# A change to a kernel

A Trainium2 kernel in raw Bass. Each change is traced through the code before it is run; then its result is given, and at the end why.

## The inputs

From the reference program:

~~~python
D_MODEL = 1024
BATCH = 1
SEQ = 256
DEPTH = 2
EPS = 1e-6
MLA_HEADS = 8
MLA_Q_LORA = 256
MLA_KV_LORA = 128
MLA_NOPE = 128
MLA_ROPE = 64
MLA_V = 128
MLA_QK = MLA_NOPE + MLA_ROPE
MLA_IN = MLA_Q_LORA + MLA_KV_LORA + MLA_ROPE
ROPE_THETA = 10000.0
Q_BLOCK = 128
MLSTM_HEADS = 8
MLSTM_V = D_MODEL // MLSTM_HEADS
MLSTM_QK = MLSTM_V // 2
MLSTM_QK_TOT = MLSTM_HEADS * MLSTM_QK
MLSTM_V_TOT = MLSTM_HEADS * MLSTM_V
MLSTM_IN = 2 * MLSTM_QK_TOT + MLSTM_V_TOT + D_MODEL + 2 * MLSTM_HEADS
MLSTM_CHUNK = 64
CONV_W = 4
GATE_CAP = 15.0
D_FF = 7 * D_MODEL // 2
N_EXPERTS = 8
TOP_K = 2
N_EVEN = (DEPTH + 1) // 2
N_ODD = DEPTH // 2
GRID_W = 64
HEAD_DIM = 64
ATT_Q_HEADS = 8
ATT_KV_HEADS = 2
ATT_Q_W = ATT_Q_HEADS * HEAD_DIM
ATT_KV_W = ATT_KV_HEADS * HEAD_DIM
HY_WIDTH = 512
HY_ORDER = 2
HY_BANDS = 16
HY_EMB = 1 + 2 * HY_BANDS
HY_FFN = 64
HY_FAST_DECAY = 0.3
HY_SLOW_DECAY = 1.5
HY_TARGET = 1e-2
GLA_HEADS = 4
GLA_DK = 64
GLA_DV = 128
GLA_RANK = 16
GLA_NORMALIZER = 16.0
def setup_inputs(seed=0):
    out = dict(first_inputs(seed))
    for name, value in second_inputs(seed + 1).items():
        if name != "x":
            out[name + "_2"] = value
    return out
def setup_inputs(seed=0):
    import zlib
    import numpy as np
    out = dict(_drawn_inputs(seed))
    spreads = {}
    factors = {'ln_mix_2': 2.943,
     'attn_qnorm_2': 8.0,
     'attn_knorm_2': 8.0,
     'hy_b1_2': 4.5,
     'hy_b2_2': 3.09,
     'hy_b3_2': 2.774,
     'hy_freq_2': 7.449,
     'gla_b_lr_2': 2.712,
     'gla_onorm_2': 6.929,
     'ln_x_2': 8.0,
     'ln_mem_2': 8.0,
     'x_qnorm_2': 8.0,
     'x_knorm_2': 8.0,
     'ln_mlp_2': 3.54}
    for name, (base, spread) in spreads.items():
        noise = np.random.default_rng([zlib.crc32(name.encode()), seed]).standard_normal(out[name].shape)
        drawn = base * np.exp(spread * noise) if base else spread * noise
        out[name] = jnp.asarray(drawn.astype(out[name].dtype))
    for name, factor in factors.items():
        out[name] = (out[name] * factor).astype(out[name].dtype)
    return out
~~~

## The kernel

This version passes the check below. Parts that the changes do not touch are left out, as marked.

~~~python
import math
from contextlib import ExitStack, contextmanager
import numpy as np
import concourse.bass as bass
from concourse import mybir
F32 = mybir.dt.float32
BF16 = mybir.dt.bfloat16
F32R = mybir.dt.float32r
I32 = mybir.dt.int32
U32 = mybir.dt.uint32
ALU = mybir.AluOpType
ACT = mybir.ActivationFunctionType
AX = mybir.AxisListType
P = 128
T = 256
TT = T // P
D = 1024
KD = D // P
EPS = 1e-6
NSLOT = 6
# ... lines 21 to 23 left out
UNIT = 256
# ... lines 25 to 76 left out
    return c
# ... lines 78 to 91 stand in the diff
        return c.enter_context(nc.sbuf_tensor(f"{name}_{nc.next_id()}", shape, dt))
    class Steps:
        def __init__(self, engine, sem):
            self.engine, self.sem, self.n = engine, sem, 0
# ... lines 96 to 101 left out
    with ctx:
        ctx.enter_context(nc.allow_non_contiguous_dma(reason="small vectors"))
        ps = ctx.enter_context(nc.psum_tensor("ps", [P, 8, 512], F32))
        slots = sb(ctx, "slots", [P, NSLOT, 2048])
        w_hi = sb(ctx, "w_hi", [P, 2, 2048], F32R)
        w_lo = sb(ctx, "w_lo", [P, 2, 2048], F32R)
        res = sb(ctx, "res", [P, KD, T])
        hn = sb(ctx, "hn", [P, KD, T])
        K = {}
        ALWAYS = ("eye", "blocks64", "rot32", "rot16", "twice0", "twice1", "causal_add", "keep_st", "gla_keep", "inv_freq")
        for name in ALWAYS:
            K[name] = sb(ctx, name, list(CONST[name].shape))
        def constant(c, *names):
            for name in names:
                K[name] = sb(c, name, list(CONST[name].shape))
            return [(K[n][:, :], A["c_" + n]) for n in names]
        ones = sb(ctx, "ones", [P, P])
        zeros = sb(ctx, "zeros", [P, 512], BF16)
        eye = K["eye"]
# ... lines 121 to 126 stand in the diff
                    for dst, src in pairs[0::2]:
                        sp.dma_start(dst, src).then_inc(landed, 16)
                    sp.wait_ge(landed, 16 * len(pairs))
                @block.scalar
# ... lines 131 to 143 stand in the diff
            for u in units:
                if not any(u[0] is s for s in srcs):
# ... lines 146 to 153 stand in the diff
                    w = units[j][1]
                    return min(P, w.shape[0]), max(1, w.shape[0] // P), w.shape[1]
                def view(tensor, k, j):
                    rows, kt, cols = shape(j)
# ... lines 158 to 164 stand in the diff
                                sp.wait_ge(products_done, j - NSLOT + 1)
                        sp.dma_start(view(slots, j % NSLOT, j), units[j][1].rearrange("(k p) n -> p k n", p=shape(j)[0])).then_inc(landed[j % NSLOT], 16)
                @block.tensor
                def _(pe):
                    for j, (src, w, kind, _, _) in enumerate(units):
                        if j >= NB:
                            e = units[j - NB][3]
                            pe.wait_ge(act_emptied if e == "act" else dve_emptied, by[e].index(j - NB) + 1)
                        if index[j] not in index[:j]:
                            pe.wait_ge(src_lo_done, index[j] + 1)
# ... lines 175 to 177 left out
                        rows, kt, cols = shape(j)
# ... lines 179 to 190 left out
                        else:
                            for m in range(TT):
                                for k in range(kt):
                                    for i, (ww, xx) in enumerate(three):
                                        mm = pe.matmul(b[:, m * cols:(m + 1) * cols], xx[0:rows, k, m * P:(m + 1) * P], ww[:, k, :],
                                                       start=(k == 0 and i == 0), stop=(k == kt - 1 and i == 2))
# ... lines 197 to 203 stand in the diff
                    else:
                        engine.wait_ge(hi_done, j + 1)
                        engine.tensor_tensor(view(w_lo, j % 2, j), view(slots, j % NSLOT, j), view(w_hi, j % 2, j).bitcast(F32), ALU.subtract).then_inc(lo_done, 1)
                def run(engine, e, emptied, first):
                    done = 0
# ... lines 209 to 217 left out
                def _(act):
                    run(act, "act", act_emptied,
                        lambda i: act.activation(pairs[i][0][:, :, :], whole[i], ACT.Copy).then_inc(src_hi_done, 1))
                @block.vector
                def _(dve):
                    def lo(i):
# ... lines 224 to 229 stand in the diff
                src = b[0:rows, 0:size]
# ... lines 231 to 241 left out
        def fm_units(src, w, dst, first="act"):
            order = ["act", "dve"] if first == "act" else ["dve", "act"]
            u = []
            for i, c in enumerate(range(0, w.shape[1], UNIT)):
                cols = min(UNIT, w.shape[1] - c)
                d = dst[:, c // P:(c + cols) // P, :] if cols >= P else dst[0:cols, c // P, :]
                u.append((src, w[:, c:c + cols], "fm", order[i % 2], copy_to(d)))
# ... lines 249 to 292 stand in the diff
                        dve.wait_ge(inverted, i + 1)
                        for g, tiles in enumerate(groups):
# ... lines 295 to 302 stand in the diff
                def _(pe):
                    for g, (srcs, dst) in enumerate(items):
                        if g >= 8:
                            pe.wait_ge(act_out if g % 2 == 0 else dve_out, (g - 8) // 2 + 1)
# ... lines 307 to 314 left out
                def _(act):
                    for g in range(0, len(items), 2):
                        act.wait_ge(turned, g + 1)
                        dst, b = outs(g)
                        act.activation(dst, b, ACT.Copy).then_inc(act_out, 1)
                @block.vector
                def _(dve):
                    for g in range(1, len(items), 2):
                        dve.wait_ge(turned, g + 1)
                        dst, b = outs(g)
# ... lines 325 to 348 stand in the diff
                def _(pe):
                    for i, (m, src, dst) in enumerate(pairs):
                        pe.matmul(bank(i)[:, 0:T], m, src, start=True, stop=True).then_inc(made, 1)
                @block.vector
                def _(dve):
# ... lines 354 to 364 stand in the diff
                pt = work[:, 5 * T:7 * T].rearrange("p (b k n) -> p b k n", b=2, k=TT)
# ... lines 366 to 435 left out
                def _(act):
# ... lines 437 to 463 left out
                            out(j - 2)
# ... lines 465 to 470 stand in the diff
            W = 256 if G else 512
            ND = W // 256
            NCH = width // W
            SL = 2 + ND
# ... lines 475 to 487 stand in the diff
                    xh, xl = sb(c, "x_hi", [P, KD, NT * P], F32R), sb(c, "x_lo", [P, KD, NT * P], F32R)
# ... lines 489 to 534 left out
                    def _(sp):
                        def body(j):
                            e = sp.value_load(jobs[0:1, bass.ds(j, 1)], min_val=0, max_val=NE - 1) if routed else None
                            def own(w):
                                return w[:, bass.ds(e, 1)].rearrange("p e k n -> p (e k) n") if routed else w
# ... lines 540 to 545 stand in the diff
                                    if G:
                                        sp.dma_start(t[:, :, 0:W], gw[:, k0:k0 + KH, bass.ds(chunk * W, W)]).then_inc(landed[slot], 16)
                                        sp.dma_start(t[:, :, W:2 * W], uw[:, k0:k0 + KH, bass.ds(chunk * W, W)]).then_inc(landed[slot], 16)
# ... lines 549 to 551 left out
                            def down_(a, q, chunk, parity):
                                for d in range(ND):
                                    slot = (q + d) % NS
# ... lines 555 to 633 left out
                    def _(act):
                        def source(n):
                            for g in range(2):
                                if routed:
                                    act.wait_ge(gathered, 2 * n + g + 1)
                                    act.activation(flat(xh[:, 4 * g:4 * g + 4, :]), bank(2 + g), ACT.Copy).then_inc(src_hi_done, 1)
# ... lines 640 to 647 stand in the diff
                                act.wait_ge(pair_free, slab(a1, q1) + 1 + R)
                                for tt in range(NT):
                                    act.activation(sg[:, tt, :], first_bank(tt, parity)[:, 0:W], ACT.Silu if G else ACT.Relu).then_inc(activated, 1)
                            def turned_out(a, parity):
                                for tt in range(NT):
# ... lines 653 to 662 stand in the diff
                                for d in range(ND):
# ... lines 664 to 745 left out
                        def _(dve):
                            for g in range(KD // 2):
                                dve.wait_ge(turned, g + 1)
                                dve.tensor_tensor(flat(res[:, 2 * g:2 * g + 2, :]), flat(res[:, 2 * g:2 * g + 2, :]), bank(g), ALU.add).then_inc(added, 1)
        def dump(name, ap):
            if dbg is None or name not in dbg:
                return
            with stage("saved") as (block, saved):
                @block.sync
                def _(sp):
                    sp.dma_start(dbg[name], ap).then_inc(saved, 16)
                    sp.wait_ge(saved, 16)
        def column(ap):
            return ap.rearrange("(k p) -> p k", p=P)
        with stage("set") as (block, set_):
            @block.gpsimd
# ... lines 762 to 785 stand in the diff
                ang, nn, rr = sb(c2, "ang", [P, 2, T]), sb(c2, "turns", [P, 2, T]), sb(c2, "reduced", [P, 2, T])
                posf = sb(c2, "posf", [P, T])
                with stage("step", "sined") as (block, step, sined):
# ... lines 789 to 796 left out
                    def _(act):
# ... lines 798 to 810 stand in the diff
                qr = sb(c1, "q_rope", [P, 4, T])
                kn = sb(c1, "k_nope", [P, 8, T])
                kr = sb(c1, "k_rope", [P, 1, T])
# ... lines 814 to 816 left out
                un = []
# ... lines 818 to 825 left out
                for h in range(8):
# ... lines 827 to 860 stand in the diff
            raw = sb(c, "qk_raw", [P, 8, 3 + T])
# ... lines 862 to 867 left out
                def _(pool):
                    pool.memset(raw[:, :, 0:3], 0.0).then_inc(padded, 1)
            un = []
# ... lines 871 to 874 left out
            for k in range(4):
                def gate_out(engine, b, k=k):
                    return nc.scalar.activation(flat(og[:, 2 * k:2 * k + 2, :]), b, ACT.Sigmoid)
# ... lines 878 to 883 stand in the diff
            B_neg, u, M, em = (sb(c, n, [8, T]) for n in ("B_neg", "u", "M", "em"))
# ... lines 885 to 979 left out
                def _(dve):
                    dve.tensor_tensor(flat(hh[:, :, :]), flat(hh[:, :, :]), flat(og[:, :, :]), ALU.mult).then_inc(gated, 1)
# ... lines 982 to 986 left out
        with ExitStack() as c:
# ... lines 988 to 992 left out
            htm_hi, htm_lo = sb(c, "h_hi", [P, TT, D], F32R), sb(c, "h_lo", [P, TT, D], F32R)
# ... lines 994 to 1000 stand in the diff
                    @block.scalar
                    def _(act):
                        act.activation(htm_hi[:, :, :], htm, ACT.Copy).then_inc(hi, 1)
                    @block.vector
                    def _(dve):
                        dve.wait_ge(hi, 1)
                        dve.tensor_tensor(flat(htm_lo[:, :, :]), flat(htm), flat(htm_hi[:, :, :]).bitcast(F32), ALU.subtract).then_inc(lo, 1)
# ... lines 1008 to 1014 left out
                    def _(pool):
                        pool.iota(number[:, :], [[1, NE]], base=0, channel_multiplier=0, allow_small_or_imprecise_dtypes=True).then_inc(numbered, 1)
                        pool.iota(row_number[:, :], [[1, CAP]], base=0, channel_multiplier=0, allow_small_or_imprecise_dtypes=True).then_inc(numbered, 1)
                        pool.iota(col_number[:, :], [[0, 1]], base=0, channel_multiplier=1, allow_small_or_imprecise_dtypes=True).then_inc(numbered, 1)
# ... lines 1019 to 1077 left out
                    def _(act):
                        act.wait_ge(differed, 2)
                        act.activation(gg[:, :, 1:2], gg[:, :, 0:1], ACT.Exp).then_inc(expd, 1)
# ... lines 1081 to 1100 left out
                def _(sp):
                    sp.dma_start(mem_dram, flat(memT[:, :, :])).then_inc(stored, 16)
                    sp.wait_ge(stored, 16)
        def layer(L):
            def of(name):
                ap = A[name][bass.ds(L, 1)]
                n = len(ap.shape)
                return ap.rearrange({2: "a k -> (a k)", 3: "a k n -> (a k) n", 4: "a b k n -> (a b) k n"}[n])
            with ExitStack() as c:
# ... lines 1110 to 1121 left out
                    def _(pool):
                        pool.memset(wlr[:, :, :], 0.0).then_inc(cleared, 1)
                load([(G["ln_mix"][:, :], column(of("ln_mix_2"))), (G["onorm"][:, :], column(of("gla_onorm_2"))),
# ... lines 1125 to 1128 left out
                      (hb[:, 0:1], of("hy_b1_2").rearrange("(p a) -> p a", a=1)), (hb[:, 1:2], of("hy_b2_2").rearrange("(p a) -> p a", a=1)),
# ... lines 1130 to 1136 stand in the diff
                    hc = sb(c1, "hy_convolved", [P, 12, T])
                    with ExitStack() as c2:
# ... lines 1139 to 1142 left out
                        with ExitStack() as c3:
                            aq, ak, av = sb(c3, "aq", [P, 4, T]), sb(c3, "ak", [P, 1, T]), sb(c3, "av", [P, TT, P])
                            with stage("padded") as (block, padded):
                                @block.gpsimd
                                def _(pool):
                                    pool.memset(hy[:, :, 0:1], 0.0).then_inc(padded, 1)
                                    pool.memset(hy[:, :, T + 1:T + 2], 0.0).then_inc(padded, 1)
# ... lines 1150 to 1165 left out
                            for n in range(12):
# ... lines 1167 to 1178 stand in the diff
                            for h in range(8):
# ... lines 1180 to 1200 left out
                un = []
                for b, (src, wn) in enumerate(((oa, "w_br_attn_2"), (oh_, "w_br_hyena_2"), (og, "w_br_gla_2"))):
                    wb = of(wn)
                    for n in range(4):
# ... lines 1205 to 1219 stand in the diff
            with ExitStack() as c:
                for n, name, k in (("ln_x", "ln_x_2", 8), ("ln_mem", "ln_mem_2", 8), ("x_qnorm", "x_qnorm_2", 2), ("x_knorm", "x_knorm_2", 2), ("ln_mlp", "ln_mlp_2", 8)):
                    G[n] = sb(c, n, [P, k])
                with ExitStack() as c1:
# ... lines 1224 to 1244 stand in the diff
                return
            with stage("saved") as (block, saved):
                @block.sync
                def _(sp):
                    sp.dma_start(dbg[name + "0"], ap[:, :, :]).then_inc(saved, 16)
                    sp.wait_ge(saved, 16)
# ... lines 1251 to 1264 left out
                    def _(pe):
                        for t in range(4):
                            pe.matmul(bank(t)[:, 0:T], wlr[:, t // 2, t % 2 * P:(t % 2 + 1) * P], lr[:, :], start=True, stop=True).then_inc(made, 1)
# ... lines 1268 to 1411 left out
                    def _(act):
                        for j, (h, tt) in enumerate(U):
                            act.wait_ge(summed, j + 1)
                            act.activation(o[:, h, tt * P:(tt + 1) * P], bank(3 + j % 3)[:, 0:P], ACT.Copy).then_inc(outed, 1)
# ... lines 1416 to 1418 left out
                    def _(dve):
                        dve.tensor_tensor(flat(og[:, :, :]), flat(og[:, :, :]), flat(o[:, :, :]), ALU.mult).then_inc(gated, 1)
# ... lines 1421 to 1434 left out
                        def _(pool):
                            pool.memset(h2[64:65, :], 1.0).then_inc(one, 1)
                        @block.tensor
                        def _(pe):
                            pe.matmul(bank(0)[0:64, 0:T], w1[:, :], K["hy_pos"][:, :], start=True, stop=True).then_inc(made, 1)
                            pe.wait_ge(sined, 1)
                            pe.matmul(bank(1)[0:64, 0:T], w2[:, :], h2[0:64, :], start=True, stop=True).then_inc(made, 1)
# ... lines 1442 to 1560 left out
                def _(sp):
                    sp.dma_start(out[0].rearrange("(t p) d -> p t d", p=P), y[:, :, :]).then_inc(stored, 16)
                    sp.wait_ge(stored, 16)
# ... lines 1564 to 1567 left out
    c1 = float(np.float32(6.28125))
    c2 = float(np.float32(two_pi - c1))
    c2 = float(np.float32(np.round(c2 * 2 ** 20) / 2 ** 20))
    c3 = two_pi - c1 - c2
# ... lines 1572 to 1581 left out
    arrays, A = {}, {}
# ... lines 1583 to 1585 left out
        A[name] = nc.dram_tensor(f"in_{name}_dram", a.shape, mybir.dt.from_np(a.dtype), kind="ExternalInput").ap()
# ... lines 1587 to 1590 left out
~~~

## The check

Each version is built for the chip and then run in the instruction-level simulator with its race detector on. The run must end, and the outputs must be finite and agree with the reference within bounds. A version can fail by a data race, a semaphore race, a deadlock, NaN or inf, wrong values, a read of memory that it has not written, or a refusal by the build. The simulator fills memory that was never written with NaN and refuses most reads of bytes that still belong to an earlier tile. The race detector takes semaphore waits and drains, with what follows from them, as order. Queue order serves between TensorE's matmuls and transposes, except in the row-tile case below; on another engine it does not order a compute instruction's write after an earlier compute instruction's read, whatever the distance. It also counts as data races, when nothing orders them, two engines on one PSUM bank and 32-partition quadrant, reads included; two matmuls from different row tiles of one tiling mode into one bank and quadrant; and two Pool instructions in which different Q7 cores both read or both write the same 16 partitions, the cores being counted from each operand's start partition. A wait on an engine's compute instruction covers its earlier compute instructions. Most reads of SBUF or PSUM bytes last written under another tensor's name are refused, padding included.

## Change 1, to the kernel above

~~~diff
--- before.py
+++ after.py
@@ -78,14 +78,19 @@
 CONST = constants()
 def program(nc, A, out, dbg=None, stop=None):
     ctx = ExitStack()
-    SEM0 = 120
+    AHEAD0 = 120
+    SEM0 = AHEAD0 + NSLOT
     engines = list(nc.engines.keys())
+    ahead_landed = [nc.alloc_semaphore(name=f"ahead_landed{k}", num=AHEAD0 + k) for k in range(NSLOT)]
+    brought = nc.alloc_semaphore(name="brought", num=AHEAD0 - 1)
+    fetched = [0]
+    pending = []
     @contextmanager
-    def stage(*names):
+    def stage(*names, first_cleared=None):
         sems = [nc.alloc_semaphore(name=f"{n}_{nc.next_id()}", num=SEM0 + k) for k, n in enumerate(names)]
         with nc.Block() as block:
             yield (block, *sems)
-        nc.multi_engine_barrier(engines, sems_to_clear=range(SEM0, SEM0 + len(names)))
+        nc.multi_engine_barrier(engines, sems_to_clear=range(first_cleared or SEM0, SEM0 + len(names)))
         for s in sems:
             nc.release_semaphore(s)
     def sb(c, name, shape, dt=F32):
@@ -121,6 +126,8 @@
         def bank(b):
             return ps[:, b, :]
         def load(pairs):
+            pairs = list(pairs) + pending
+            pending.clear()
             with stage("landed") as (block, landed):
                 @block.sync
                 def _(sp):
@@ -131,13 +138,40 @@
                 def _(act):
                     for dst, src in pairs[1::2]:
                         act.dma_start(dst, src).then_inc(landed, 16)
+        def load_later(pairs):
+            pending.extend(pairs)
+        def bring_pending(block):
+            pairs = list(pending)
+            pending.clear()
+            if pairs:
+                @block.gpsimd
+                def _(pool):
+                    for dst, src in pairs:
+                        pool.dma_start(dst, src).then_inc(brought, 16)
+                    pool.wait_ge(brought, 16 * len(pairs))
+        def slab_view(slot, w):
+            rows, kt, cols = min(P, w.shape[0]), max(1, w.shape[0] // P), w.shape[1]
+            return slots[0:rows, slot, 0:kt * cols].rearrange("p (k n) -> p k n", k=kt)
+        def unit_slabs(units, count):
+            return [(slab_view(j, u[1]), [(slab_view(j, u[1]), u[1].rearrange("(k p) n -> p k n", p=min(P, u[1].shape[0])))])
+                    for j, u in enumerate(units[:count])]
+        def fetch_ahead(block, slabs):
+            fetched[0] = len(slabs)
+            if slabs:
+                @block.sync
+                def _(sp):
+                    for k, (_, transfers) in enumerate(slabs):
+                        for dst, src in transfers:
+                            sp.dma_start(dst, src).then_inc(ahead_landed[k], 16)
         def split_source(c, srcs, name):
             pairs = []
             for s in srcs:
                 pairs.append((sb(c, name + "_hi", list(s.shape), F32R), sb(c, name + "_lo", list(s.shape), F32R)))
             return pairs
-        def linear(units):
+        def linear(units, after=None):
             n = len(units)
+            here = fetched[0]
+            fetched[0] = 0
             NB = 8
             by = {e: [j for j, u in enumerate(units) if u[3] == e] for e in ("act", "dve")}
             srcs, index = [], []
@@ -146,8 +180,9 @@
                     srcs.append(u[0])
                 index.append(next(i for i, s in enumerate(srcs) if s is u[0]))
             with ExitStack() as c, stage(*[f"landed{s}" for s in range(NSLOT)], "products_done", "act_emptied", "dve_emptied",
-                                         "src_hi_done", "src_lo_done", "hi_done", "lo_done") as (block, *sems):
+                                         "src_hi_done", "src_lo_done", "hi_done", "lo_done", first_cleared=brought.num) as (block, *sems):
                 landed, (products_done, act_emptied, dve_emptied, src_hi_done, src_lo_done, hi_done, lo_done) = sems[:NSLOT], sems[NSLOT:]
+                bring_pending(block)
                 pairs = split_source(c, srcs, "x")
                 whole = [s[:, :, :] for s in srcs]
                 def shape(j):
@@ -158,7 +193,7 @@
                     return tensor[0:rows, k, 0:kt * cols].rearrange("p (k n) -> p k n", k=kt)
                 @block.sync
                 def _(sp):
-                    for j in range(n):
+                    for j in range(here, n):
                         if j >= NSLOT:
                             sp.wait_ge(lo_done, j - NSLOT + 1)
                             if shape(j - NSLOT)[2] < P:
@@ -197,7 +232,10 @@
                         mm.then_inc(products_done, 1)
                 def split(engine, j, e):
                     if e == "act":
-                        engine.wait_ge(landed[j % NSLOT], 16 * (j // NSLOT + 1))
+                        if j < here:
+                            engine.wait_ge(ahead_landed[j], 16)
+                        else:
+                            engine.wait_ge(landed[j % NSLOT], 16 * (j // NSLOT + (j % NSLOT >= here)))
                         if j >= 2:
                             engine.wait_ge(products_done, j - 1)
                         engine.activation(view(w_hi, j % 2, j), view(slots, j % NSLOT, j), ACT.Copy).then_inc(hi_done, 1)
@@ -224,6 +262,8 @@
                         dve.wait_ge(src_hi_done, i + 1)
                         dve.tensor_tensor(pairs[i][1][:, :, :], whole[i], pairs[i][0][:, :, :].bitcast(F32), ALU.subtract).then_inc(src_lo_done, 1)
                     run(dve, "dve", dve_emptied, lo)
+                    if after:
+                        after(dve, len(by["dve"]), dve_emptied)
         def copy_to(dst):
             rows, size = dst.shape[0], int(np.prod(dst.shape[1:]))
             def f(engine, b):
@@ -249,44 +289,70 @@
             return u
         def residual_units(src, w):
             return [(src, w[:, c:c + UNIT], "fm", "dve", add_to(res[:, c // P:c // P + 2, :])) for c in range(0, D, UNIT)]
-        def rmsnorm(parts):
-            with ExitStack() as c, stage("squared", "summed", "shifted", "rooted", "inverted", "scaled") as \
-                    (block, squared, summed, shifted, rooted, inverted, scaled):
+        def rmsnorm(parts, ahead=()):
+            with ExitStack() as c, stage("squared", "dve_squared", "halved", "summed", "shifted", "rooted", "inverted", "scaled") as \
+                    (block, squared, dve_squared, halved, summed, shifted, rooted, inverted, scaled):
+                bring_pending(block)
+                fetch_ahead(block, ahead)
                 sq, ms, rs = [], [], []
                 for i, (src, groups, mat, width, gain, dst) in enumerate(parts):
-                    sq.append(slots[:, i, 0:src.shape[1] * T].rearrange("p (k n) -> p k n", n=T))
-                    ms.append(slots[:, 4 + i, 0:len(groups) * T].rearrange("p (k n) -> p k n", n=T))
+                    sq.append(slots[:, NSLOT - 1 - i, 0:src.shape[1] * T].rearrange("p (k n) -> p k n", n=T))
+                    ms.append(slots[:, NSLOT - 1 - len(parts) - i, 0:len(groups) * T].rearrange("p (k n) -> p k n", n=T))
                     rs.append(ms[i])
+                assert len(ahead) <= NSLOT - 2 * len(parts)
                 nb = 0
                 area = []
                 for part in parts:
                     g = len(part[1])
                     area.append(ps[:, nb:nb + (g + 1) // 2, :].rearrange("p b n -> p (b n)"))
                     nb += (g + 1) // 2
+                whole = [len(part[1]) == 1 and len(part[1][0]) == KD for part in parts]
+                HALF, QUARTER = KD // 2, KD // 4
+                summed_tiles = [[list(range(HALF))] if w else part[1] for w, part in zip(whole, parts)]
                 @block.scalar
                 def _(act):
                     for i, (src, groups, mat, width, gain, dst) in enumerate(parts):
-                        act.activation(sq[i], src, ACT.Square).then_inc(squared, 1)
+                        if whole[i]:
+                            for k in (0, QUARTER):
+                                act.activation(sq[i][:, k:k + QUARTER, :], src[:, k:k + QUARTER, :], ACT.Square).then_inc(squared, 1)
+                        else:
+                            act.activation(sq[i], src, ACT.Square).then_inc(squared, 2)
                     for i in range(len(parts)):
                         act.wait_ge(shifted, i + 1)
                         act.activation(ms[i], ms[i], ACT.Sqrt).then_inc(rooted, 1)
                 @block.tensor
                 def _(pe):
+                    n = 0
                     for i, (src, groups, mat, width, gain, dst) in enumerate(parts):
-                        pe.wait_ge(squared, i + 1)
-                        for g, tiles in enumerate(groups):
+                        if not whole[i]:
+                            pe.wait_ge(squared, 2 * i + 2)
+                        for g, tiles in enumerate(summed_tiles[i]):
                             for k in tiles:
+                                if whole[i] and k % QUARTER == 0:
+                                    n += 1
+                                    pe.wait_ge(halved, n)
                                 mm = pe.matmul(area[i][:, g * T:(g + 1) * T], mat[:, :], sq[i][:, k, :],
                                                start=(k == tiles[0]), stop=(k == tiles[-1]))
                         mm.then_inc(summed, 1)
                 @block.vector
                 def _(dve):
+                    n = 0
+                    for i, (src, groups, mat, width, gain, dst) in enumerate(parts):
+                        if whole[i]:
+                            for k in (0, QUARTER):
+                                own = slice(HALF + k, HALF + k + QUARTER)
+                                dve.tensor_tensor(sq[i][:, own, :], src[:, own, :], src[:, own, :], ALU.mult).then_inc(dve_squared, 1)
+                            for k in (0, QUARTER):
+                                n += 1
+                                dve.wait_ge(dve_squared, n)
+                                dve.wait_ge(squared, 2 * i + k // QUARTER + 1)
+                                dve.tensor_tensor(sq[i][:, k:k + QUARTER, :], sq[i][:, k:k + QUARTER, :],
+                                                  sq[i][:, HALF + k:HALF + k + QUARTER, :], ALU.add).then_inc(halved, 1)
                     for i, (src, groups, mat, width, gain, dst) in enumerate(parts):
                         g = len(groups)
                         dve.wait_ge(summed, i + 1)
                         dve.tensor_scalar(flat(ms[i]), area[i][:, 0:g * T], 1.0 / width, EPS,
                                           ALU.mult, ALU.add).then_inc(shifted, 1)
-                    done = 0
                     for i, (src, groups, mat, width, gain, dst) in enumerate(parts):
                         dve.wait_ge(rooted, i + 1)
                         dve.reciprocal(rs[i], ms[i]).then_inc(inverted, 1)
@@ -295,8 +361,8 @@
                             for k in tiles:
                                 dve.scalar_tensor_tensor(out=dst[:, k, :], in0=src[:, k, :], scalar=gain(k), in1=rs[i][:, g, :],
                                                          op0=ALU.mult, op1=ALU.mult).then_inc(scaled, 1)
-        def norm_model(src, gain, dst):
-            rmsnorm([(src[:, :, :], [list(range(KD))], ones, D, lambda k: gain[:, k:k + 1], dst)])
+        def norm_model(src, gain, dst, ahead=()):
+            rmsnorm([(src[:, :, :], [list(range(KD))], ones, D, lambda k: gain[:, k:k + 1], dst)], ahead)
         def transposes(items):
             with stage("turned", "act_out", "dve_out") as (block, turned, act_out, dve_out):
                 @block.tensor
@@ -325,24 +391,26 @@
                         dve.tensor_copy(dst, b).then_inc(dve_out, 1)
         def flat(x):
             return x.rearrange("p a n -> p (a n)")
-        def rotate(src, n, rot, cos, sin):
+        def rotate(items, rot, cos, sin):
+            tiles = [src[:, k, :] for src, n in items for k in range(n)]
+            n = len(tiles)
             with ExitStack() as c, stage("swapped", "sine_part", "cos_part", "turned") as (block, swapped, sine_part, cos_part, turned):
                 t1 = slots[:, 5, 0:n * T].rearrange("p (k n) -> p k n", n=T)
                 @block.tensor
                 def _(pe):
                     for k in range(n):
-                        pe.matmul(bank(k)[:, 0:T], rot[:, :], src[:, k, :], start=True, stop=True).then_inc(swapped, 1)
+                        pe.matmul(bank(k)[:, 0:T], rot[:, :], tiles[k], start=True, stop=True).then_inc(swapped, 1)
                 @block.vector
                 def _(dve):
                     for k in range(n):
                         dve.wait_ge(swapped, k + 1)
                         dve.tensor_tensor(t1[:, k, :], bank(k)[:, 0:T], sin, ALU.mult).then_inc(sine_part, 1)
                     for k in range(n):
-                        dve.tensor_tensor(src[:, k, :], src[:, k, :], cos, ALU.mult).then_inc(cos_part, 1)
+                        dve.tensor_tensor(tiles[k], tiles[k], cos, ALU.mult).then_inc(cos_part, 1)
                     for k in range(n):
                         dve.wait_ge(sine_part, k + 1)
                         dve.wait_ge(cos_part, k + 1)
-                        dve.tensor_tensor(src[:, k, :], src[:, k, :], t1[:, k, :], ALU.add).then_inc(turned, 1)
+                        dve.tensor_tensor(tiles[k], tiles[k], t1[:, k, :], ALU.add).then_inc(turned, 1)
         def spread(pairs):
             with stage("made", "out") as (block, made, outed):
                 @block.tensor
@@ -354,11 +422,12 @@
                     for i, (m, src, dst) in enumerate(pairs):
                         dve.wait_ge(made, i + 1)
                         dve.tensor_copy(dst, bank(i)[:, 0:T]).then_inc(outed, 1)
-        def attention(heads, scale, causal):
+        def attention(heads, scale, causal, ahead=()):
             U = [(h, q) for h in range(len(heads)) for q in range(TT)]
             with ExitStack() as c, stage("scored", "masked", "topped", "biased", "expd", "inverted", "weighted", "turned",
                                          "keys_first", "mixed", "out") as \
                     (block, scored, masked, topped, biased, expd, inverted, weighted, turned, keys_first, mixed, outed):
+                fetch_ahead(block, ahead)
                 work = slots[:, 5, :]
                 s = work[:, 0:2 * T].rearrange("p (b n) -> p b n", b=2)
                 pr = work[:, 2 * T:5 * T].rearrange("p (b n) -> p b n", b=3)
@@ -465,6 +534,18 @@
                     turn(len(U) - 1)
                     out(len(U) - 2)
                     out(len(U) - 1)
+        def mlp_slabs(gate, up, width):
+            W, KH = (256 if gate is not None else 512), KD // 2
+            slabs = []
+            for h in range(2):
+                t = slots[:, h, :].rearrange("p (k n) -> p k n", k=KH)
+                k0 = h * KH
+                if gate is not None:
+                    transfers = [(t[:, :, 0:W], gate[:, k0:k0 + KH, 0:W]), (t[:, :, W:2 * W], up[:, k0:k0 + KH, 0:W])]
+                else:
+                    transfers = [(t[:, kk:kk + 2, :], up[:, k0 + kk:k0 + kk + 2, 0:W]) for kk in (0, 2)]
+                slabs.append((t, transfers))
+            return slabs
         def mlp(src, gate, up, down, width, routed=None):
             G = gate is not None
             NT = 1 if routed else TT
@@ -475,13 +556,16 @@
             NS = 6 if G else 4
             R = 3 if routed else 2
             KH = KD // 2
+            here = fetched[0]
+            fetched[0] = 0
             PAIRS = NCH // 2
             SLABS = NCH * SL
             with ExitStack() as outer_scope:
                 y = sb(outer_scope, "y", [P, NT, D])
                 with ExitStack() as c, stage(*[f"landed{s}" for s in range(NS)], "pair_free", "hi_done", "lo_done",
                                              "src_hi_done", "src_lo_done", "activated", "hidden", "turned", "turned_hi", "turned_lo",
-                                             "act_out", "dve_out", "chosen", "shared", "gathered", "scattered", "added") as (block, *sems):
+                                             "act_out", "dve_out", "chosen", "shared", "gathered", "scattered", "added",
+                                             first_cleared=brought.num) as (block, *sems):
                     landed = sems[:NS]
                     (pair_free, hi_done, lo_done, src_hi_done, src_lo_done, activated, hidden, turned, turned_hi, turned_lo,
                      act_out, dve_out, chosen, shared, gathered, scattered, added) = sems[NS:]
@@ -540,6 +624,8 @@
                             gw, uw, dw = own(gate) if G else None, own(up), own(down)
                             def first(a, q, chunk, parity, prev):
                                 for h in range(2):
+                                    if prev is None and q + h < here:
+                                        continue
                                     slot, k0 = (q + h) % NS, h * KH
                                     t = slots[:, slot, :].rearrange("p (k n) -> p k n", k=KH)
                                     sp.wait_ge(lo_done, slab(a, q + h) + 1)
@@ -640,8 +726,11 @@
                                 else:
                                     act.activation(xh[:, 4 * g:4 * g + 4, :], src[:, 4 * g:4 * g + 4, :], ACT.Copy).then_inc(src_hi_done, 1)
                         def body(j):
-                            def hi(a, q):
-                                act.wait_ge(landed[q % NS], 32 * (a * (2 * SL // NS) + q // NS + 1))
+                            def hi(a, q, prev=True):
+                                if prev is None and q < here:
+                                    act.wait_ge(ahead_landed[q], 32)
+                                else:
+                                    act.wait_ge(landed[q % NS], 32 * (a * (2 * SL // NS) + q // NS + (q % NS >= here)))
                                 act.wait_ge(pair_free, slab(a, q) + 1)
                                 act.activation(his[q % R], slots[:, q % NS, :], ACT.Copy).then_inc(hi_done, 1)
                             def activate(a, parity, a1, q1):
@@ -653,10 +742,10 @@
                                     act.wait_ge(turned, NT * (2 * a + parity) + tt + 1)
                                     act.activation(hth[:, tt, :], turn_bank(tt)[:, 0:W], ACT.Copy).then_inc(turned_hi, 1)
                             def first(a, q, chunk, parity, prev):
-                                hi(a, q)
+                                hi(a, q, prev)
                                 if prev:
                                     activate(*prev)
-                                hi(a, q + 1)
+                                hi(a, q + 1, prev)
                                 if prev:
                                     turned_out(*prev[:2])
                             def down_(a, q, chunk, parity):
@@ -762,24 +851,24 @@
             def _(pool):
                 pool.memset(ones[:, :], 1.0).then_inc(set_, 1)
                 pool.memset(zeros[:, :], 0.0).then_inc(set_, 1)
-        load([(K[n][:, :], A["c_" + n]) for n in ALWAYS])
+        load_later([(K[n][:, :], A["c_" + n]) for n in ALWAYS])
         G = {}
         def vec(c, name, ap, n):
             G[name] = sb(c, name, [P, n])
             return (G[name][:, :], column(ap))
+        load_later([vec(ctx, "norm_mix0", A["norm_mix"][0], KD), vec(ctx, "norm_mix1", A["norm_mix"][1], KD),
+              vec(ctx, "norm_ffn0", A["norm_ffn"][0], KD), vec(ctx, "norm_ffn1", A["norm_ffn"][1], KD),
+              vec(ctx, "final_norm", A["final_norm"], KD)])
         with ExitStack() as c:
             x_tm = sb(c, "x_tm", [P, TT, D])
             load([(x_tm[:, :, :], A["x"][0].rearrange("(t p) d -> p t d", p=P))])
             transposes([([(x_tm[:, t, k * P:(k + 1) * P], kk * T + t * P) for kk, k in enumerate((2 * g, 2 * g + 1)) for t in range(TT)],
                          flat(res[:, 2 * g:2 * g + 2, :])) for g in range(KD // 2)])
-        load([vec(ctx, "norm_mix0", A["norm_mix"][0], KD), vec(ctx, "norm_mix1", A["norm_mix"][1], KD),
-              vec(ctx, "norm_ffn0", A["norm_ffn"][0], KD), vec(ctx, "norm_ffn1", A["norm_ffn"][1], KD),
-              vec(ctx, "final_norm", A["final_norm"], KD)])
         dump("x", res[:, :, :])
         with ExitStack() as c:
             cos = sb(c, "cos", [P, T])
             sin = sb(c, "sin", [P, T])
-            load([vec(c, "q_norm", A["mla_q_norm"][0], 2), vec(c, "kv_norm", A["mla_kv_norm"][0], 1)])
+            load_later([vec(c, "q_norm", A["mla_q_norm"][0], 2), vec(c, "kv_norm", A["mla_kv_norm"][0], 1)])
             with ExitStack() as c2:
                 pos = sb(c2, "pos", [P, T], I32)
                 load([(pos[:, :], A["positions"][0].partition_broadcast(P))])
@@ -798,13 +887,14 @@
                         act.wait_ge(step, 3 + REDUCE_STEPS)
                         act.activation(cos[:, :], rr[:, 0, :], ACT.Sin).then_inc(sined, 1)
                         act.activation(sin[:, :], rr[:, 1, :], ACT.Sin).then_inc(sined, 1)
-            norm_model(res, G["norm_mix0"], hn)
             with ExitStack() as c1:
                 lat = sb(c1, "latents", [P, 4, T])
                 w = A["mla_w_in"][0]
-                linear([(hn, w[:, 0:256], "fm", "act", copy_to(lat[:, 0:2, :])),
-                        (hn, w[:, 256:384], "fm", "dve", copy_to(lat[:, 2, :])),
-                        (hn, w[:, 384:448], "fm", "act", copy_to(lat[0:64, 3, :]))])
+                un = [(hn, w[:, 0:256], "fm", "act", copy_to(lat[:, 0:2, :])),
+                      (hn, w[:, 256:384], "fm", "dve", copy_to(lat[:, 2, :])),
+                      (hn, w[:, 384:448], "fm", "act", copy_to(lat[0:64, 3, :]))]
+                norm_model(res, G["norm_mix0"], hn, unit_slabs(un, 3))
+                linear(un)
                 rmsnorm([(lat[:, 0:2, :], [[0, 1]], ones, 256, lambda k: G["q_norm"][:, k:k + 1], lat[:, 0:2, :]),
                          (lat[:, 2:3, :], [[0]], ones, 128, lambda k: G["kv_norm"][:, 0:1], lat[:, 2:3, :])])
                 qn = sb(c1, "q_nope", [P, 8, T])
@@ -827,34 +917,33 @@
                     un.append((lat_kv, wkv[:, h * 256 + 128:h * 256 + 256], "tm", ("act", "dve")[h % 2],
                                copy_to(vv[:, :, h * P:(h + 1) * P])))
                 linear(un)
-                rotate(qr, 4, K["rot32"], cos[:, :], sin[:, :])
-                rotate(kr, 1, K["rot32"], cos[:, :], sin[:, :])
+                rotate([(qr, 4), (kr, 1)], K["rot32"], cos[:, :], sin[:, :])
                 o = sb(c1, "o", [P, 8, T])
                 hd = []
                 for h in range(8):
                     lo = h % 2 * 64
                     hd.append(([(qn[:, h, :], kn[:, h, :]), (qr[lo:lo + 64, h // 2, :], kr[lo:lo + 64, 0, :])],
                                (lambda kt, m, h=h: vv[:, kt, h * P:(h + 1) * P]), 0, o[:, h:h + 1, :]))
-                attention(hd, 192 ** -0.5, True)
-                linear(residual_units(o, A["mla_w_out"][0]))
+                un = residual_units(o, A["mla_w_out"][0])
+                attention(hd, 192 ** -0.5, True, unit_slabs(un, 4))
+                linear(un)
         dump("mla", res[:, :, :])
         def rows(w):
             return w.rearrange("(k p) n -> p k n", p=P)
-        norm_model(res, G["norm_ffn0"], hn)
         wg, wu, wd = A["ffn_w_gate"][0], A["ffn_w_up"][0], A["ffn_w_down"][0]
+        norm_model(res, G["norm_ffn0"], hn, mlp_slabs(rows(wg), rows(wu), 3584))
         mlp(hn, rows(wg), rows(wu), rows(wd), 3584)
         dump("ffn", res[:, :, :])
         if stop == "ffn":
             return
-        norm_model(res, G["norm_mix1"], hn)
         with ExitStack() as c:
             NH = 8
             w = A["mlstm_w_in"][0]
-            load(constant(c, "row_select"))
-            load([vec(c, "head_norm", A["mlstm_head_norm"][0], 8), vec(c, "conv_b", A["mlstm_conv_b"][0], 8)])
+            load_later(constant(c, "row_select"))
+            load_later([vec(c, "head_norm", A["mlstm_head_norm"][0], 8), vec(c, "conv_b", A["mlstm_conv_b"][0], 8)])
             conv_w = sb(c, "conv_w", [P, 4, 8])
             gate_b = sb(c, "gate_b", [8, 2])
-            load([(conv_w[:, j, :], column(A["mlstm_conv_w"][0][j])) for j in range(4)]
+            load_later([(conv_w[:, j, :], column(A["mlstm_conv_w"][0][j])) for j in range(4)]
                  + [(gate_b[:, :], A["mlstm_gate_b"][0].rearrange("(a p) -> p a", p=8))])
             og = sb(c, "out_gate", [P, 8, T])
             v = sb(c, "v", [P, TT, D])
@@ -878,6 +967,7 @@
                 un.append((hn, w[:, 2048 + k * 256:2048 + (k + 1) * 256], "fm", "act", gate_out))
             un.append((hn, w[:, 3072:3080], "fm", "dve", copy_to(gi[:, :])))
             un.append((hn, w[:, 3080:3088], "fm", "dve", copy_to(gf[:, :])))
+            norm_model(res, G["norm_mix1"], hn, unit_slabs(un, 4))
             linear(un)
             one8 = sb(c, "one8", [8, T])
             bb = sb(c, "bias15", [8, 2])
@@ -994,7 +1084,7 @@
             with ExitStack() as c1:
                 htm = slots[:, 0, :].rearrange("p (t d) -> p t d", t=TT)
                 lg = sb(c1, "logits", [P, TT, NE])
-                load(constant(c1, "row_select", "earlier"))
+                load_later(constant(c1, "row_select", "earlier"))
                 linear([(hn, A["moe_router"][0], "tm", "act", copy_to(lg[:, :, :]))])
                 transposes([([(hn[:, 4 * g + k, t * P:(t + 1) * P], k * P) for k in range(4)], htm[:, t, g * 512:(g + 1) * 512]) for t in range(TT) for g in range(2)])
                 with stage("hi", "lo") as (block, hi, lo):
@@ -1130,7 +1220,6 @@
                       *[(hf[:, j:j + 1], of("hy_freq_2")[j].rearrange("(p a) -> p a", a=1)) for j in range(2)],
                       *[(wlr[16 * d:16 * d + 16, d, :], of("gla_w_lr_2")[d]) for d in range(2)],
                       *[(blr[:, d, :], column(of("gla_b_lr_2")[d])) for d in range(2)]])
-                norm_model(res, G["ln_mix"], hn)
                 gates = sb(c, "gates", [P, 24, T])
                 oa, oh_, og = (sb(c, n, [P, 4, T]) for n in ("o_attn", "o_hyena", "o_gla"))
                 with ExitStack() as c1:
@@ -1167,12 +1256,12 @@
                                 def sigmoid_out(engine, b, n=n):
                                     return nc.scalar.activation(flat(gates[:, 2 * n:2 * n + 2, :]), b, ACT.Sigmoid)
                                 un.append((hn, w_in[:, 3872 + n * 256:4128 + n * 256], "fm", "act", sigmoid_out))
+                            load_later(constant(c3, "axial_cos", "axial_sin"))
+                            norm_model(res, G["ln_mix"], hn, unit_slabs(un, 4))
                             linear(un)
-                            load(constant(c3, "axial_cos", "axial_sin"))
                             rmsnorm([(aq[:, :, :], [[k] for k in range(4)], K["blocks64"], 64, lambda k: qg[:, 0:1], aq),
                                      (ak[:, :, :], [[0]], K["blocks64"], 64, lambda k: kg[:, 0:1], ak)])
-                            rotate(aq, 4, K["rot16"], K["axial_cos"][:, :], K["axial_sin"][:, :])
-                            rotate(ak, 1, K["rot16"], K["axial_cos"][:, :], K["axial_sin"][:, :])
+                            rotate([(aq, 4), (ak, 1)], K["rot16"], K["axial_cos"][:, :], K["axial_sin"][:, :])
                             kk = sb(c3, "k_twice", [P, 2, T])
                             spread([(K["twice0"][:, :], ak[:, 0, :], kk[:, 0, :]), (K["twice1"][:, :], ak[:, 0, :], kk[:, 1, :])])
                             hd = []
@@ -1205,15 +1294,13 @@
                         def gated(engine, bk, k=8 * b + 2 * n):
                             return nc.vector.tensor_tensor(flat(gates[:, k:k + 2, :]), flat(gates[:, k:k + 2, :]), bk, ALU.mult)
                         un.append((src, wb[:, n * 256:(n + 1) * 256], "fm", "dve", gated))
-                linear(un)
-                with stage("two", "three") as (block, two, three):
-                    @block.vector
-                    def _(dve):
+                def add_branches(dve, taken, emptied):
+                    for b in (1, 2):
                         for n in range(4):
-                            dve.tensor_tensor(gates[:, 2 * n:2 * n + 2, :], gates[:, 2 * n:2 * n + 2, :], gates[:, 8 + 2 * n:10 + 2 * n, :], ALU.add).then_inc(two, 1)
-                        for n in range(4):
-                            dve.wait_ge(two, n + 1)
-                            dve.tensor_tensor(gates[:, 2 * n:2 * n + 2, :], gates[:, 2 * n:2 * n + 2, :], gates[:, 16 + 2 * n:18 + 2 * n, :], ALU.add).then_inc(three, 1)
+                            dve.wait_ge(emptied, taken + (0 if b == 1 else n + 1))
+                            dve.tensor_tensor(gates[:, 2 * n:2 * n + 2, :], gates[:, 2 * n:2 * n + 2, :],
+                                              gates[:, 8 * b + 2 * n:8 * b + 2 * n + 2, :], ALU.add).then_inc(emptied, 1)
+                linear(un, add_branches)
                 dumpl("mixed", gates[:, 0:8, :])
                 linear(residual_units(gates[:, 0:8, :], of("w_out_2")))
             dumpl("mix", res)
@@ -1224,21 +1311,23 @@
                     memT = sb(c1, "memory", [P, KD, T])
                     load([(flat(memT[:, :, :]), mem_dram)] + [(G[n][:, :], column(of(n + "_2"))) for n in ("ln_x", "ln_mem", "x_qnorm", "x_knorm", "ln_mlp")])
                     mn = sb(c1, "memory_normed", [P, KD, T])
-                    rmsnorm([(res[:, :, :], [list(range(KD))], ones, D, lambda k: G["ln_x"][:, k:k + 1], hn),
-                             (memT[:, :, :], [list(range(KD))], ones, D, lambda k: G["ln_mem"][:, k:k + 1], mn)])
                     q, k_, v = sb(c1, "q", [P, 8, T]), sb(c1, "k", [P, 8, T]), sb(c1, "v", [P, TT, D])
                     wv = of("x_wv_2")
-                    linear(fm_units(hn, of("x_wq_2"), q) + fm_units(mn, of("x_wk_2"), k_)
-                           + [(mn, wv[:, n * 256:(n + 1) * 256], "tm", ("act", "dve")[n % 2], copy_to(v[:, :, n * 256:(n + 1) * 256])) for n in range(4)])
+                    un = (fm_units(hn, of("x_wq_2"), q) + fm_units(mn, of("x_wk_2"), k_)
+                          + [(mn, wv[:, n * 256:(n + 1) * 256], "tm", ("act", "dve")[n % 2], copy_to(v[:, :, n * 256:(n + 1) * 256])) for n in range(4)])
+                    rmsnorm([(res[:, :, :], [list(range(KD))], ones, D, lambda k: G["ln_x"][:, k:k + 1], hn),
+                             (memT[:, :, :], [list(range(KD))], ones, D, lambda k: G["ln_mem"][:, k:k + 1], mn)], unit_slabs(un, 2))
+                    linear(un)
                     pairs = [[0, 1], [2, 3], [4, 5], [6, 7]]
                     rmsnorm([(q[:, :, :], pairs, ones, 256, lambda k: G["x_qnorm"][:, k % 2:k % 2 + 1], q),
                              (k_[:, :, :], pairs, ones, 256, lambda k: G["x_knorm"][:, k % 2:k % 2 + 1], k_)])
                     hd = [([(q[:, 2 * h + j, :], k_[:, 2 * h + j, :]) for j in range(2)],
                            (lambda kt, m, h=h: v[:, kt, (2 * h + m) * P:(2 * h + m + 1) * P]), 0, hn[:, 2 * h:2 * h + 2, :]) for h in range(4)]
-                    attention(hd, 256 ** -0.5, False)
-                    linear(residual_units(hn, of("x_wo_2")))
+                    un = residual_units(hn, of("x_wo_2"))
+                    attention(hd, 256 ** -0.5, False, unit_slabs(un, 4))
+                    linear(un)
                 dumpl("cross", res)
-                norm_model(res, G["ln_mlp"], hn)
+                norm_model(res, G["ln_mlp"], hn, mlp_slabs(None, rows(of("mlp_w1_2")), 4096))
             mlp(hn, None, rows(of("mlp_w1_2")), rows(of("mlp_w2_2")), 4096)
         def dumpl(name, ap):
             if dbg is None or name + "0" not in dbg:
~~~

### Trace

**Step 1. Hunks in order.**
- `program`/`stage`: `ahead_landed` takes semaphores 120 to 125, `brought` 119, and SEM0 moves to 126. `first_cleared` widens the clear.
- `load` also takes `pending`. New: `load_later`, `bring_pending` (Pool DMAs, `brought`), `slab_view`, `unit_slabs`, `fetch_ahead` (SP DMAs into slots 0 up).
- `linear`: starts at `here`, new landing counts, clears from 119, `after` hook.
- `rmsnorm`: square tiles in slot 5-i, means in slot 5-len(parts)-i; squares divided between ACT and DVE; semaphores `dve_squared` and `halved`; `squared` by 2 for other parts.
- `rotate`: five tiles in one stage, banks 0 to 4, t1 in slot 5.
- `attention`: prefetch. `mlp_slabs`, `mlp`: two slabs prefetched, new landing counts.
- Call sites: loads deferred, norms moved beside their `linear`, branch additions moved into `add_branches`.

**Step 2. Semaphore ranges.** The largest stage is `mlp` with G: 6 + 17 = 23 names, 126 to 148, below 256. Prefetch increments must outlive `rmsnorm`. Its stage passes no `first_cleared`, so it clears from 126 only. `linear` and `mlp` clear from 119, after the barrier. Whether the builder reserves 119 is not printed.

**Step 3. Does `brought` ever start nonzero?** `rmsnorm` leaves it at 16*len(pairs). In the mLSTM part there are 1+2+4+1 = 8 pairs, so Pool waits for 128; the next call is `linear(un)`, which has no pending pairs and clears 119. The axial constants follow the same path: 2 pairs, 32, then `linear`. The router `linear` brings its own two constants and clears at its end. The first two `load_later` groups go into `load([(x_tm...` and the MLA norms into `load([(pos...`, both through `landed`. No second bring meets an old value in the printed lines.

**Step 4. Are deferred bytes read too early?** `transposes` needs `eye`; the x_tm load contains it. `inv_freq` is there also. `G["norm_mix0"]` is in that load. `q_norm` arrives with pos, before the angle stage. `head_norm`, `conv_w` and `gate_b` are waited for by Pool inside the norm stage, and the barrier follows. The units' epilogues shown there copy or apply Sigmoid and do not use them. `axial_cos` lands before `rotate`. The readers of `earlier` come after the router `linear`.

**Step 5. Slots in `rmsnorm`.** One part: squares in 5, means in 4, prefetch in 0 to 3; the assertion gives 4 <= 4. Two parts: squares 5 and 4, means 3 and 2, prefetch 0 and 1; 2 <= 2. Squares fill 8*256 = 2048 floats, exactly one slot. The prefetch has no wait, but the preceding stage's barrier ended all uses of slots 0 to 3.

**Step 6. Square and half sums, whole part i=0.** ACT squares tiles 0:2 (`squared` 1) and 2:4 (`squared` 2). DVE squares 4:6 and 6:8 (`dve_squared` 1, 2). The first add waits `dve_squared` 1 and `squared` 1, writes 0:2 and makes `halved` 1; the second waits 2 and 2. PE waits `halved` 1 at k=0 and 2 at k=2, with start at k=0 and stop at k=3. The result is the sum of all eight squares. For part i=1, n is 3 and 4 on both engines, and `squared` is waited for at 2*1+0+1 = 3, then 4. The DVE read after its own write has a semaphore, one of the cures that the Trainium skill's VectorE page gives. Part 1 sums into bank 1 while DVE reads bank 0, so no collision.

**Step 7. Other parts.** The latent norm has two non-whole parts: ACT adds 2 each, PE waits 2 and 4. Can a compute instruction add 2? The Trainium skill's overview says that compute semaphores increment by 1, while its examples give no encoding limit. The printed lines do not settle a refusal; this remains a residual doubt. In-place output to `lat` follows `squared`, then `summed`, then the DVE wait, so it is ordered after ACT's read. The later scale also reads `lat` itself, tile by tile, with the same element pattern.

**Step 8. `linear` counts with here=4.** Units 0 to 3: ACT waits `ahead_landed[j]` at 16, one transfer each. j=4: landed[4] >= 16*(0+1). j=6, slot 0: 16*(1+0) = 16, its first SP transfer. j=10, slot 4: 16*(1+1) = 32. With here=2, j=8 (slot 2): 32, and slot 2 had j=2 and j=8. With three units and here=3, SP issues nothing. The w_lo subtraction waits `hi_done`, which follows ACT's wait. Refill at j=6 waits `lo_done` 1. The slab view equals the old view. Counts agree.

**Step 9. `mlp` counts.** G: NS=6, SL=3, 2*SL//NS=1. q=0,1 at the first pass wait `ahead_landed` 32, two transfers each. At a=1, q=0: 32*(1+0+0) = 32, the first SP slab in slot 0. At a=0, q=2: 32. Without G: W=512, NS=4, SL=4; q=4, slot 0: 32*(0+1+0) = 32, right; q=6, slot 2: 64, right after q=2 and q=6. At a=1, q=0: 32*(2+0+0) = 64, after q=4 and a=1 q=0, right. Routed: here=0, every count keeps its +1. SP skips exactly where `prev is None` and q+h < 2. The calls giving `prev` are left out. Slab shapes: [P,4,512] from two 256-column halves, or two pairs of 512-column rows, match the consumer.

**Step 10. Does anything stand between prefetch and consumer?** All six norm prefetches and both attention prefetches are directly followed by their `linear` or `mlp`. `attention` shows only slot 5 (`work`, up to 7*256 = 1792 floats); its lines 366 to 435 are left out.

**Step 11. `rotate`.** Five tiles use 1280 floats in slot 5 and banks 0 to 4. DVE waits `swapped` 5 before it first overwrites any source, so PE reads are finished. The additions wait both parts.

**Step 12. `add_branches`.** Twelve DVE units leave `dve_emptied` at 12. First additions wait 12 and raise it to 16; second addition n waits 12+n+1, the increment of addition n. PE's last wait on it is for unit 11-8=3, value 4. Only DVE increments it. Gates 16 to 23 are covered by the wait for 12. The sum order matches the removed stage.

**Step 13. Moved norms and space.** `hn` is rewritten just before its units; the printed lines between the old and new positions issue nothing that reads it. The axial tables add 2 KiB during the large `linear`; the total cannot be formed from the printed lines.

**Step 14. Weighing.** No ordering or count fault was found. The riskiest new access is ACT's read of prefetched slots across a barrier; `engine.wait_ge(ahead_landed[j], 16)` and, in `mlp`, the wait for 32 close it. Residual doubts are the increment of 2, semaphore 119 and the 2 KiB. The forecast is a pass.

Verdict before the run: it passes the check (chance of passing: 80 in 100).

### Result

The version failed with a semaphore race.

~~~text
SemaphoreRace: Pool (I-5205) drains, which waits for semaphore $119 brought to reach 160, the software DGE's count for the DMAs it queued on it, but the semaphore is at 32 after being decremented or cleared without a dma_reset: on hardware Pool is still waiting (dma_reset the semaphore before clearing it).
~~~

## Trying a fix

The message says that Pool's software DGE expects `brought` (119) at 160, while the semaphore holds 32. The norm before the mLSTM `linear` brings 1+2+4+1 = 8 pairs: 128. That `linear` clears from 119 through `first_cleared=brought.num`. The router `linear` brings two constants: 32. The queue's count runs on: 128+32 = 160. The change set this off with `pool.dma_start(dst, src).then_inc(brought, 16)` on a semaphore that is cleared without `dma_reset`. Step 3 checked only the program's own waits. A repair has to reset the queue's count, never clear 119, or leave the software DGE. Issuing from SP does the last, as `load` does with its cleared `landed`. It covers the axial tables too, and needs no count carried across `layer` calls.

~~~diff
--- before.py
+++ after.py
@@ -141,13 +141,13 @@
         def load_later(pairs):
             pending.extend(pairs)
-        def bring_pending(block):
+        def take_pending():
             pairs = list(pending)
             pending.clear()
+            return pairs
+        def bring(sp, pairs):
+            for dst, src in pairs:
+                sp.dma_start(dst, src).then_inc(brought, 16)
             if pairs:
-                @block.gpsimd
-                def _(pool):
-                    for dst, src in pairs:
-                        pool.dma_start(dst, src).then_inc(brought, 16)
-                    pool.wait_ge(brought, 16 * len(pairs))
+                sp.wait_ge(brought, 16 * len(pairs))
         def slab_view(slot, w):
             rows, kt, cols = min(P, w.shape[0]), max(1, w.shape[0] // P), w.shape[1]
@@ -156,7 +156,7 @@
             return [(slab_view(j, u[1]), [(slab_view(j, u[1]), u[1].rearrange("(k p) n -> p k n", p=min(P, u[1].shape[0])))])
                     for j, u in enumerate(units[:count])]
-        def fetch_ahead(block, slabs):
+        def fetch_ahead(block, slabs, extras=()):
             fetched[0] = len(slabs)
-            if slabs:
+            if slabs or extras:
                 @block.sync
                 def _(sp):
@@ -164,4 +164,5 @@
                         for dst, src in transfers:
                             sp.dma_start(dst, src).then_inc(ahead_landed[k], 16)
+                    bring(sp, extras)
         def split_source(c, srcs, name):
             pairs = []
@@ -183,5 +184,5 @@
                                          "src_hi_done", "src_lo_done", "hi_done", "lo_done", first_cleared=brought.num) as (block, *sems):
                 landed, (products_done, act_emptied, dve_emptied, src_hi_done, src_lo_done, hi_done, lo_done) = sems[:NSLOT], sems[NSLOT:]
-                bring_pending(block)
+                extras = take_pending()
                 pairs = split_source(c, srcs, "x")
                 whole = [s[:, :, :] for s in srcs]
@@ -194,4 +195,5 @@
                 @block.sync
                 def _(sp):
+                    bring(sp, extras)
                     for j in range(here, n):
                         if j >= NSLOT:
@@ -293,6 +295,5 @@
             with ExitStack() as c, stage("squared", "dve_squared", "halved", "summed", "shifted", "rooted", "inverted", "scaled") as \
                     (block, squared, dve_squared, halved, summed, shifted, rooted, inverted, scaled):
-                bring_pending(block)
-                fetch_ahead(block, ahead)
+                fetch_ahead(block, ahead, take_pending())
                 sq, ms, rs = [], [], []
                 for i, (src, groups, mat, width, gain, dst) in enumerate(parts):
~~~

No printed line then queues a Pool DMA on 119, so no software count can disagree with a clear. SP waits for every deferred byte inside the same stage, and the barrier still precedes its readers. Neither SP wait depends on another engine, so no cycle arises. SP carries one program per block, with prefetch first in norms. Tile space is unchanged. The main risk is a fault that the stop hid in the later expert, branch or `mlp` code. Chance of passing: 78 in 100.

The patched version passed the check.

The run confirms that issuing the deferred transfers from SP cures the fault; the patched version was not run on a chip. The same edit in `rmsnorm` also covers the axial tables, though no run tested either place alone. In `linear`, `bring(sp, extras)` adds more order than needed: SP waits for the router's constants before it issues any weight slab, so that overlap is given up. The wait could follow the slab loop.

## Why change 1 failed

The rule that decides the case comes from the message: the software DGE keeps a count for the semaphore of the DMAs queued on it, and a clear without a dma_reset does not lower that count. The kernel's own `pool.wait_ge(brought, 16 * len(pairs))` is met; the Pool drain is not.

Before the change these transfers went through `load`, from SP and ACT on `landed`, so that count was not involved. The message speaks of hardware, but no chip run was done.

The trace in hindsight. Step 3 stopped short. It computed the right 128, noted that `linear` clears 119, and closed with "No second bring meets an old value in the printed lines." That sentence holds for the semaphore's value. The error was to take that value for the only state a clear must reset. The issuer was never questioned: `@block.gpsimd` with `pool.dma_start` means the software DGE, as the Trainium skill's DMA page states.

The printed code showed one fixed `brought` used by Pool, cleared by `sems_to_clear=range(first_cleared or SEM0, ...)` with no dma_reset printed beside it, then used by Pool again. That was a reason to ask what else a clear leaves behind. The rule that the count outlives the clear had to be known from the checker.

Step 2 noted the clear from 119, but its only doubt there was whether 119 was reserved. Step 14 carried the error on with "No ordering or count fault was found." Step 7's doubt about an increment of 2 came to nothing in the check: the patched version keeps it. That says nothing about a chip.

To carry over. When a change puts DMAs on the Pool queue with a semaphore that is cleared or decremented and then used by that queue again, check that a dma_reset precedes the clear. Where none does, the queue's count is the sum over all uses since the last dma_reset, not only since the last clear.
